# A change to a kernel

A Trainium2 kernel in Tile. Each change is traced through the code before it is run; then its result is given, and at the end why.

## The inputs

From the reference program:

~~~python
D_MODEL = 1024
BATCH = 1
SEQ = 1024
DEPTH = 1
DEC_BATCH = 1
DEC_SEQ = 32
PAST_LEN = 512
CHUNK = 64
N_HEADS = 16
HEAD_DIM = 64
ATTN_WIDTH = N_HEADS * HEAD_DIM
CONV_WIDTH = D_MODEL
CONV_K = 31
CONV_HIST = CONV_K - 1
Q_BLOCK = 128
EPS = 1e-6
OFF_Q = 0
OFF_K = OFF_Q + ATTN_WIDTH
OFF_V = OFF_K + ATTN_WIDTH
OFF_F = OFF_V + ATTN_WIDTH
OFF_GA = OFF_F + N_HEADS
OFF_UA = OFF_GA + ATTN_WIDTH
OFF_UB = OFF_UA + CONV_WIDTH
OFF_GB = OFF_UB + CONV_WIDTH
OFF_MA = OFF_GB + CONV_WIDTH
OFF_MB = OFF_MA + D_MODEL
IN_WIDTH = OFF_MB + D_MODEL
kernel_name = "fox_conformer_gated_hybrid_step"
_drawn_inputs = setup_inputs
def setup_inputs(seed: int = 0) -> dict:
    key = jax.random.key(seed)
    ks = jax.random.split(key, 20)
    nrm = lambda k, shape, scale: jax.random.normal(k, shape, jnp.float32) * scale
    return {
        "x_prompt": nrm(ks[0], (BATCH, SEQ, D_MODEL), 1.0),
        "x_sample": nrm(ks[1], (DEC_BATCH, DEC_SEQ, D_MODEL), 1.0),
        "cache_k": nrm(ks[2], (DEPTH, DEC_BATCH, PAST_LEN, N_HEADS, HEAD_DIM), 1.0),
        "cache_v": nrm(ks[3], (DEPTH, DEC_BATCH, PAST_LEN, N_HEADS, HEAD_DIM), 1.0),
        "cache_logf": jax.nn.log_sigmoid(nrm(ks[4], (DEPTH, DEC_BATCH, PAST_LEN, N_HEADS), 1.0) + 2.5),
        "state_conv": nrm(ks[5], (DEPTH, DEC_BATCH, CONV_HIST, CONV_WIDTH), 0.5),
        "norm_g": 1.0 + nrm(ks[6], (DEPTH, D_MODEL), 0.02),
        "w_in": nrm(ks[7], (DEPTH, D_MODEL, IN_WIDTH), D_MODEL ** -0.5),
        "b_f": jax.random.uniform(ks[8], (DEPTH, N_HEADS), jnp.float32, 1.0, 4.0),
        "q_g": 1.0 + nrm(ks[9], (DEPTH, HEAD_DIM), 0.02),
        "k_g": 1.0 + nrm(ks[10], (DEPTH, HEAD_DIM), 0.02),
        "w_dw": nrm(ks[11], (DEPTH, CONV_K, CONV_WIDTH), CONV_K ** -0.5),
        "b_dw": nrm(ks[12], (DEPTH, CONV_WIDTH), 0.02),
        "ln_g": 1.0 + nrm(ks[13], (DEPTH, CONV_WIDTH), 0.02),
        "ln_b": nrm(ks[14], (DEPTH, CONV_WIDTH), 0.02),
        "w_pa": nrm(ks[15], (DEPTH, ATTN_WIDTH, D_MODEL), ATTN_WIDTH ** -0.5),
        "w_pb": nrm(ks[16], (DEPTH, CONV_WIDTH, D_MODEL), CONV_WIDTH ** -0.5),
        "w_out": nrm(ks[17], (DEPTH, D_MODEL, D_MODEL), D_MODEL ** -0.5),
    }
def setup_inputs(seed=0):
    import zlib
    import numpy as np
    out = dict(_drawn_inputs(seed))
    spreads = {}
    factors = {'cache_logf': 6.42, 'q_g': 8.0, 'b_dw': 7.667, 'ln_g': 8.0, 'ln_b': 8.0}
    for name, (base, spread) in spreads.items():
        noise = np.random.default_rng([zlib.crc32(name.encode()), seed]).standard_normal(out[name].shape)
        drawn = base * np.exp(spread * noise) if base else spread * noise
        out[name] = __import__('jax').numpy.asarray(drawn.astype(out[name].dtype))
    for name, factor in factors.items():
        out[name] = (out[name] * factor).astype(out[name].dtype)
    return out
~~~

## The kernel

This version passes the check below. Parts that the changes do not touch are left out, as marked.

~~~python
from contextlib import ExitStack
import numpy as np
import concourse.bass as bass
import concourse.tile as tile
from concourse import mybir
F32 = mybir.dt.float32
F32R = mybir.dt.float32r
BF16 = mybir.dt.bfloat16
AF = mybir.ActivationFunctionType
ALU = mybir.AluOpType
AX = mybir.AxisListType
D = 1024
T = 1024
TS = 32
TT = T + TS
PAST = 512
H = 16
HD = 64
KT = 8
# ... lines 20 to 25 left out
R_U, R_V, R_T, R_S = 0.3, 0.25, 0.3, 0.15
HB = 264
HT = 2 * HB
# ... lines 29 to 32 left out
VC = 260
GROUPS = ("ua", "ub", "ga", "ma", "k", "q", "gb", "mb")
OUTW = ("pb", "pa", "out")
WIDX = {(g, f): i * 8 + f for i, g in enumerate(GROUPS + OUTW) for f in range(8)}
# ... lines 37 to 42 left out
def build(tc, xT, xt, wv, wf, ckT, cv, clT, stT, vec, cst, yT, kT, vO, lfO, cpT, csT):
# ... lines 44 to 46 left out
    def pool(name, bufs=1, stack=es, **kw):
# ... lines 48 to 56 left out
    s_g = {g: dram.tile([8, 128, TT], F32, name=f"s_{g}") for g in ("ma", "mb", "ga", "gb")}
# ... lines 58 to 67 left out
    def f32(ap):
        return ap.bitcast(F32)
    def load_raw(key, offset=2000):
        with tc.high_priority(offset=offset):
            rawp.append(rawp.pop(0))
            raw = rawp[-1].tile([128, KT, 128], F32, name="raw", tag="raw", bufs=1)
            nc.sync.dma_start(raw, wf[WIDX[key]])
        return raw
    def split_w(raw, offset=2000):
        with tc.high_priority(offset=offset):
            wh = wps[0].tile([128, KT, 128], F32R, name="wh", tag="wh")
            nc.scalar.copy(wh, raw)
            wl = wps[0].tile([128, KT, 128], F32R, name="wl", tag="wl")
            for k0, k1 in WSP:
                nc.gpsimd.tensor_sub(wl[:, k0:k1, :], raw[:, k0:k1, :], f32(wh[:, k0:k1, :]))
        return wh, wl
    def mms(ps, w, rh, rl, sl, kts=range(KT), first=True, last=True):
        wh, wl = w
        n, N = 0, 3 * len(kts)
        for kt in kts:
            for a, b in ((wh, rh), (wl, rh), (wh, rl)):
                nc.tensor.matmul(ps, a[:, kt, :], b(kt, sl), start=(first and n == 0), stop=(last and n == N - 1))
# ... lines 90 to 93 left out
    chores = []
    pace = {"tick": 0, "n": 0, "rate": 0.0, "credit": 0.0}
    def later(n, fn):
        pace["n"] += 1
        late.append((pace["tick"] + n, pace["n"], fn))
        late.sort(key=lambda e: e[:2])
    def beat():
        pace["tick"] += 1
        while late and late[0][0] <= pace["tick"]:
            late.pop(0)[2]()
        if taps or chores:
            pace["credit"] += pace["rate"]
        while pace["credit"] >= 0 and (taps or chores):
            if chores:
                cost, fn = chores.pop(0)
                fn()
            else:
                cost = taps.pop(0)() or 1.0
            pace["credit"] -= cost
# ... lines 113 to 138 left out
    xh = xp.tile([128, KT, TT], F32R, name="xh", tag="h")
    xl = xp.tile([128, KT, TT], F32R, name="xl", tag="l")
    X = lambda kt, sl: xh[:, kt, sl]
    XL = lambda kt, sl: xl[:, kt, sl]
# ... lines 143 to 147 left out
        def tile(self, *a, **k):
            self.n += 1
            return (pq if self.n % 5 == 4 else pjA).tile(*a, **k)
# ... lines 151 to 154 left out
    cvp = pool("cvp", 2, stack=pcv, side="right")
    pwp = ExitStack()
    wps.append(pool("wp", 2, stack=pwp, side="right"))
    rawp.append(wps[0])
# ... lines 159 to 170 left out
        with tc.high_priority(offset=3000):
# ... lines 172 to 202 left out
    def conv_taps(f):
# ... lines 204 to 216 left out
        taps.extend(items[:4] + pend + items[4:])
# ... lines 218 to 234 left out
    def u_steps(f, pj):
# ... lines 236 to 245 left out
        for g, ev in (("ub", ev_ub), ("ua", ev_ua)):
# ... lines 247 to 265 left out
    with tc.high_priority(offset=9000):
# ... lines 267 to 269 left out
        nc.sync.dma_start(raws[0], wf[WIDX["ub", 0]])
        nc.sync.dma_start(vec_t, vec)
        nc.sync.dma_start(raws[1], wf[WIDX["ua", 0]])
# ... lines 273 to 300 left out
    half = slice(0, D // 2), slice(D // 2, D)
# ... lines 302 to 311 left out
    def root(t0, nt):
        rs = rs9[:, t0:t0 + nt]
# ... lines 314 to 318 left out
    def scale(t, h, pool=False):
        r = rows(t)
        x, f = xtok[t][:r, half[h]], rs9[:r, t:t + 1]
# ... lines 322 to 326 left out
    def x_split(c, ws, u, jobs):
# ... lines 328 to 342 left out
        for kt in range(KT):
# ... lines 344 to 348 left out
            nc.scalar.mul(xh[:, kt, sl], pt[:, :n], vcol(V_NG, kt))
            nc.vector.scalar_tensor_tensor(xl[:, kt, sl], pt[:, :n], vcol(V_NG, kt), f32(xh[:, kt, sl]),
# ... lines 351 to 353 left out
            behind.append(lambda kt=kt: project(kt))
# ... lines 355 to 363 left out
    def low(i, p, eng):
# ... lines 365 to 368 left out
    squares(1, sl=half[0])
    squares(1, False, half[1], part)
    nc.vector.tensor_add(rs9[:, 1:2], rs9[:, 1:2], part)
    step = root(0, 2)
# ... lines 373 to 379 left out
    low(0, 0, nc.vector)
    steps_of = {}
    def rooted(t0, nt):
        steps_of[t0] = root(t0, nt)
# ... lines 384 to 388 left out
    plan.extend([("ub", 1), ("ua", 1)] + [("v", c) for c in range(4)] + [("ub", 2), ("ua", 2)])
    V, G = nc.vector, nc.gpsimd
    x_split(0, ws0, u0, {
        0: [lambda: low(1, 0, V), lambda: high(0, 1), lambda: low(0, 1, G)],
        1: [lambda: high(1, 1), lambda: low(1, 1, V), lambda: high(0, 2), lambda: low(0, 2, G)],
        2: [lambda: high(1, 2), lambda: low(1, 2, G), lambda: squares(2)],
# ... lines 395 to 413 left out
    rawp.extend(pool(f"rx{i}", 1, stack=prw, side="right") for i in range(2))
# ... lines 415 to 420 left out
    nc.vector.tensor_add(xsm, f32(xh[:, :, T:]), f32(xl[:, :, T:]))
    def split_v(c):
        wh2, wl2, raws2 = [], [], []
        for hf in range(2):
            with tc.high_priority(offset=1500):
                raw = vp.tile([128, 4, VC], F32, name="vraw", tag="vraw", bufs=2)
                nc.sync.dma_start(raw, wv[c, :, hf * 4:hf * 4 + 4, :])
                wh = vp.tile([128, 4, VC], F32R, name="vwh", tag="vwh", bufs=4)
                nc.scalar.copy(wh, raw)
                wl = vp.tile([128, 4, VC], F32R, name="vwl", tag="vwl", bufs=4)
                for k in (0, 2):
                    nc.gpsimd.tensor_sub(wl[:, k:k + 2, :], raw[:, k:k + 2, :], f32(wh[:, k:k + 2, :]))
            wh2.append(wh)
            wl2.append(wl)
            raws2.append(raw)
        def running():
# ... lines 437 to 441 left out
            pace["credit"] -= 1.3
            later(4, lambda: gathered(ps))
# ... lines 444 to 448 left out
            nc.vector.tensor_reduce(vs, v4.rearrange("p j n -> p n j"), axis=AX.X, op=ALU.add)
            nc.vector.tensor_copy(z[:TS, 8, 4 * c:4 * c + 4], vs[:, 256:])
            nc.sync.dma_start(vO[T:, 256 * c:256 * c + 256], vs[:, :256])
            nc.sync.dma_start(s_vs[:, 256 * c:256 * c + 256], vs[:, :256])
        later(14, running)
        return wh2, wl2
    pace["rate"] = R_U
    u_proj(1, pj)
    for c in range(4):
        if c == 2:
            while ("done", 0) not in sides:
                pump(1)
            def shifted():
                shift_of(sides["y", 0])
                taps[:0] = sums(0)
            later(6, shifted)
        pace["rate"] = R_V
        wh2, wl2 = split.pop(("v", c))
        for t in range(8):
            ps = pj.tile([128, 512], F32, name="pjv", tag="pj")
            n = 0
            for kt in range(KT):
                sl = slice(t * 128, t * 128 + 128)
                wh, wl = wh2[kt // 4][:, kt % 4, :], wl2[kt // 4][:, kt % 4, :]
                for a, b in ((xh[:, kt, sl], wh), (xl[:, kt, sl], wh), (xh[:, kt, sl], wl)):
                    nc.tensor.matmul(ps[:, :VC], a, b, start=(n == 0), stop=(n == 23))
                    n += 1
                beat()
            if t == 2:
                fetch()
            vf = vp.tile([128, 256], F32, name="vf", tag="vf", bufs=6)
            nc.scalar.copy(vf, ps[:, :256])
            vb = vp.tile([128, 4, 128], F32R, name="vb", tag="vb", bufs=5)
            nc.scalar.copy(vb[:, :, 0:64], ps[:, :256].rearrange("p (h d) -> p h d", h=4))
            nc.scalar.copy(z[:, t, 4 * c:4 * c + 4], ps[:, 256:260])
            nc.sync.dma_start(vO[t * 128:t * 128 + 128, 256 * c:256 * c + 256], vf)
            def low(ps=ps, vb=vb, t=t, c=c):
                nc.vector.tensor_sub(vb[:, :, 64:128], ps[:, :256].rearrange("p (h d) -> p h d", h=4),
                                     f32(vb[:, :, 0:64]))
                nc.sync.dma_start(s_v[t, :, 4 * c:4 * c + 4, :], f32(vb))
            later(3, low)
    pvw.close()
    pst = ExitStack()
    pt = pool("pt", 1, stack=pst)
    pw = pool("pw", 1, stack=pst)
    ptm = ExitStack()
    tm = pool("tm", 1, stack=ptm, side="right")
    t2 = [pt.tile([128, 4, HT], F32R, name=f"t2{a}") for a in "hl"]
    t3 = [pt.tile([128, 4, HT], F32R, name=f"t3{a}") for a in "hl"]
    t1f = tm.tile([128, 4, HT], F32, name="t1f")
    LO, HI = slice(0, HT), slice(HT, TT)
    def parts(dst, j, t, eng=None):
        nc.scalar.copy(dst[0][:, j, :], t)
# ... lines 502 to 509 stand in the diff
            (0.4, lambda: nc.vector.tensor_sub(b12, b12, b22)),
# ... lines 511 to 517 stand in the diff
        if e:
            pairs += [("ub", e, "ua", e)]
        if i == 5:
            pairs += [("gb", 4, "gb", 5)]
    pairs += [("gb", 6, "gb", 7)] + [("ga", f, "ga", f + 1) for f in range(0, 8, 2)]
    NP = len(pairs)
    BP = 56
    LEAD = 22
    W = {}
    S0 = [0]
    def at(t, fn):
        later(t - pace["tick"], fn)
    def raws_of(i):
        if i >= NP:
            return
        g, f, g2, f2 = pairs[i]
        with tc.high_priority(offset=2500):
            w = W[i] = {}
            for a, key in (("a", (g, f)), ("b", (g2, f2))):
                w[a] = pw.tile([128, KT, 128], F32, name="raw" + a, tag="raw" + a, bufs=2)
                nc.sync.dma_start(w[a], wf[WIDX[key]])
            w["a11"], w["a12"] = w["a"][:, 0:4, :], w["a"][:, 4:8, :]
            w["a21"], w["a22"] = w["b"][:, 0:4, :], w["b"][:, 4:8, :]
    def w_sum(i, dst, x, y, own=None):
        w = W[i]
        if own:
            w[dst] = pw.tile([128, 4, 128], F32, name=own, tag=own)
        else:
# ... lines 546 to 552 stand in the diff
            wl = pw.tile([128, 4, 128], F32R, name="swl", tag="swl", bufs=4)
            nc.gpsimd.tensor_sub(wl, raw, f32(wh))
        W[i][k] = wh, wl
    def prepare(i):
        if i >= NP:
            return
        s = S0[0] + i * BP
# ... lines 560 to 568 stand in the diff
    def x_block(k0, s):
        return tuple((lambda kt, c, a=a: a[:, k0 + kt, s.start + c * HB:s.start + c * HB + HB]) for a in (xh, xl))
    OPS = {"b11": x_block(0, LO), "t1": x_block(0, HI), "b21": x_block(4, LO), "b22": x_block(4, HI)}
    def t_op(name, t):
        OPS[name] = tuple((lambda kt, c, a=a: a[:, kt, c * HB:c * HB + HB]) for a in t)
    t_op("t2", t2)
    t_op("t3", t3)
    raws_of(0)
    raws_of(1)
    S0[0] = pace["tick"] + 6 * KT
    prepare(0)
    for j in range(4):
        chores.append((0.0, lambda j=j: t_build(j)))
    pace["rate"] = R_T
    u_proj(2, pj)
    assert pace["tick"] == S0[0]
    while chores:
        chores.pop(0)[1]()
    t1 = (xh[:, 0:4, HI], xl[:, 0:4, HI])
    for j in range(4):
        parts(t1, j, t1f[:, j, :])
    ptm.close()
    prw.close()
    pwp.close()
    pps.close()
    pt4 = pool("pt4", 1, stack=pst)
    ev = pool("ev", 1, stack=pst)
    psW = pool("psW", 1, stack=pst, space=PS)
    t4 = [pt4.tile([128, 4, HT], F32R, name=f"t4{a}") for a in "hl"]
    t_op("t4", t4)
    pfp = ExitStack()
    pkq = ExitStack()
# ... lines 601 to 607 stand in the diff
    def bank(tag="B"):
        return psW.tile([128, 2, 512], F32, name="ps" + tag, tag=tag)
    def two(ap):
        return ap.rearrange("p (c n) -> p c n", c=2)
    def tile_t():
        return ev.tile([128, HT], F32, name="t", tag="t", bufs=3)
    def mul_u(u, half, a, b):
        if half:
            nc.vector.tensor_mul(u[:, 30 + HT:30 + T], a[:, :T - HT], b[:, :T - HT])
            nc.vector.tensor_mul(u[:, 60 + T:60 + T + TS], a[:, T - HT:], b[:, T - HT:])
        else:
            nc.vector.tensor_mul(u[:, 30:30 + HT], a, b)
    class Gates:
        def __init__(self, s, g, f, g2, f2):
            self.rows = (g, f), (g2, f2)
            self.fn = AF.Silu if g[0] == "g" else None
        def block(self, r, half, put):
            t = tile_t()
            put(t)
            g, f = self.rows[r]
            if self.fn is not None:
                nc.scalar.activation(t, t, self.fn)
            nc.sync.dma_start(s_g[g][f, :, HI if half else LO], t)
        def c11(self, b):
            t = tile_t()
            if self.fn is None:
                nc.scalar.copy(two(t), b)
            else:
                nc.scalar.activation(two(t), b, self.fn)
            g, f = self.rows[0]
            nc.sync.dma_start(s_g[g][f, :, LO], t)
    class Inputs:
        def __init__(self, s, g, f, g2, f2):
            self.f = f
            self.kept = {}
        def block(self, r, half, put):
            if not half:
                self.u = u = u_tile(self.f)
                put(u[:, 30:30 + HT])
                nc.vector.tensor_mul(u[:, 30:30 + HT], u[:, 30:30 + HT], self.sig)
                return
            t = tile_t()
            put(t)
            if r:
                self.ua = t
                return
            nc.scalar.activation(t, t, AF.Sigmoid)
            def end():
                mul_u(self.u, 1, self.ua, t)
                u_done(self.f)
            later(3, end)
        def c11(self, b):
            self.sig = tile_t()
            nc.scalar.activation(two(self.sig), b, AF.Sigmoid)
    class Keys:
        def __init__(self, s, g, f, g2, f2):
            self.f, self.s = f, s
            self.n = {}
        def tile(self, r):
            if r not in self.n:
                self.n[r] = kqps[0].tile([128, TT], F32, name="qn", tag=f"qn{r}")
            return self.n[r]
        def block(self, r, half, put):
            sl = HI if half else LO
            put(self.tile(r)[:, sl])
            self.norm(r, half)
        def c11(self, b):
            nc.scalar.copy(two(self.tile(0)[:, LO]), b)
            self.norm(0, 0)
        def norm(self, r, half):
            f, qn = self.f, self.tile(r)
            gv, dst, smp = (qg8, s_q, qs_t) if r else (vec_t[:, V_KG:V_KG + 1], s_k, ks_t)
# ... lines 680 to 690 stand in the diff
                nc.vector.tensor_sub(s[0], s[2], f32(s[1]))
            def root():
                pm = bank()
                for c in range(2):
# ... lines 695 to 701 stand in the diff
                nc.vector.scalar_tensor_tensor(qn[:, sl], qn[:, sl], gv, s[2], op0=ALU.mult, op1=ALU.mult)
            def out():
                nc.scalar.copy(s[1][:, :n], qn[:, o:o + n])
                nc.gpsimd.tensor_sub(s[0][:, :n], qn[:, o:o + n], f32(s[1][:, :n]))
                nc.sync.dma_start(dst[0, f * 128:(f + 1) * 128, o:o + n], f32(s[1][:, :n]))
                nc.sync.dma_start(dst[1, f * 128:(f + 1) * 128, o:o + n], f32(s[0][:, :n]))
                if not r:
# ... lines 709 to 715 stand in the diff
        s = S0[0] + i * BP
        assert pace["tick"] == s
        prepare(i + 1)
        at(s + 34, lambda: raws_of(i + 2))
        p = KIND.get(pairs[i][0], Gates)(s, *pairs[i])
        ps = {}
        kept = {}
        def p1_out():
            kept["v"] = ev.tile([128, HT], F32, name="v", tag="v")
            nc.scalar.copy(two(kept["v"]), ps[0])
        def n2_out():
            kept["n"] = ev.tile([128, HT], F32, name="n", tag="n")
            nc.vector.tensor_sub(two(kept["n"]), ps[1], two(kept["v"]))
        def v3_out():
            nc.vector.tensor_add(two(kept["v"]), ps[2], two(kept["n"]))
        def c22(t):
            nc.vector.tensor_sub(two(t), two(kept["v"]), ps[3])
        def c21(t):
            nc.vector.tensor_add(two(t), ps[2], two(kept["n"]))
# ... lines 735 to 743 stand in the diff
                ps[b] = bank("ABCD"[b])[:, :, :HB]
            for c in range(2):
                for kt in range(4):
                    for n, (a, x) in enumerate(((wh, oh), (wl, oh), (wh, ol))):
                        nc.tensor.matmul(ps[b][:, c, :], a[:, kt, :], x(kt, c), start=(first and kt == 0 and n == 0),
                                         stop=(kt == 3 and n == 2), skip_group_check=not first)
                    beat()
        del W[i]
    NZ = 9 * H
    zf = z.rearrange("p a b -> p (a b)")
    def small(name):
        return fps[0].tile([128, NZ], F32, name=name, tag=name)
    def log_sigmoid():
        fps.append(pool("fp", 1, stack=pfp, side="right"))
        lf = fps[0].tile([128, 9, H], F32, name="lf")
        lff = lf.rearrange("p a b -> p (a b)")
        az, ee, s2, ac = small("az"), small("ee"), small("s2"), small("ac")
        V = nc.vector
        ops = [
            lambda: V.tensor_add(z, z, vec_t[:, V_BF:V_BF + H].unsqueeze(1).broadcast_to([128, 9, H])),
            lambda: (V.scalar_tensor_tensor(az, zf, -1.0, zf, op0=ALU.mult, op1=ALU.max),
                     nc.scalar.activation(ee, az, AF.Exp, scale=-1.0)),
            lambda: V.tensor_scalar(ac, ee, 2.0, None, op0=ALU.add),
            lambda: V.reciprocal(ac, ac),
            lambda: V.tensor_mul(ee, ee, ac),
            lambda: V.tensor_mul(s2, ee, ee),
            lambda: V.tensor_scalar(ac, s2, 1.0 / 17, None, op0=ALU.mult),
        ]
        for m in range(7, 0, -1):
            ops.append(lambda m=m: V.scalar_tensor_tensor(ac, ac, 1.0 / (2 * m + 1), s2, op0=ALU.add, op1=ALU.mult))
        ops += [
            lambda: V.scalar_tensor_tensor(ac, ac, 1.0, ee, op0=ALU.add, op1=ALU.mult),
            lambda: V.tensor_scalar(az, zf, 0.0, None, op0=ALU.min),
            lambda: (V.scalar_tensor_tensor(lff, ac, -2.0, az, op0=ALU.mult, op1=ALU.add),
                     nc.sync.dma_start(lfO, lff)),
        ]
        chores.extend([(0.3, op) for op in ops])
        sides["lf"] = lf
    def forget_sums():
        lf = sides["lf"]
        lfT = fps[0].tile([H, TT], F32, name="lfT")
        def turned(c):
            pt = bank()[:, 0, :]
            for t in range(4 * c, min(4 * c + 4, 9)):
                r = 128 if t < 8 else TS
                nc.tensor.transpose(pt[:H, (t % 4) * 128:(t % 4) * 128 + r], lf[:r, t, :], ident[:r, :r])
            w = min(512, TT - c * 512)
            nc.vector.tensor_copy(lfT[:, c * 512:c * 512 + w], pt[:H, :w])
            if c == 2:
                forget_rows(lfT)
        for c in range(3):
            later(8 * c, lambda c=c: turned(c))
    def forget_rows(lfT):
# ... lines 797 to 814 left out
        def out():
# ... lines 816 to 819 left out
            for i, rw in enumerate((ch, cl)):
# ... lines 821 to 825 left out
        chores.extend(ops + [(0.0, out)])
    def to_keys():
        while chores:
            chores.pop(0)[1]()
        pfp.close()
        kqps.append(pool("kqp", 1, stack=pkq, side="right"))
    def tables_again():
        sides["tables"] = nc.scalar.preload_act_table_set("exp_and_others")
    def layernorm():
        shift = sides["shift"]
        def over_channels(acc, half):
            pm = bank()[:, :, :HB]
            for c in range(2):
                o = half * HT + c * HB
                nc.tensor.matmul(pm[:, c, :], ones_f, acc[:, o:o + HB], start=True, stop=True)
            return pm
        def means(half):
            sl = HI if half else LO
            nc.scalar.mul(two(mean[:, sl]), over_channels(mean, half), 1.0 / D)
        def spread(half):
            sl = HI if half else LO
            t = tile_t()
            nc.scalar.activation(t, mean[:, sl], AF.Square)
            pm = over_channels(rstd, half)
            nc.vector.scalar_tensor_tensor(two(rstd[:, sl]), pm, 1.0 / D, two(t), op0=ALU.mult, op1=ALU.subtract)
            nc.vector.tensor_scalar(rstd[:, sl], rstd[:, sl], EPS, None, op0=ALU.add)
        def root(half):
            sl = HI if half else LO
            v, y, w = rstd[:, sl], tile_t(), tile_t()
            nc.scalar.activation(y, v, AF.Ln)
            nc.scalar.activation(y, y, AF.Exp, scale=-0.5)
            nc.vector.tensor_copy(w, v)
            newton(v, w, y)
            nc.vector.tensor_add(mean[:, sl], mean[:, sl], shift[:, sl])
        return [lambda f=f, h=h: f(h) for f in (means, spread, root) for h in range(2)]
    class Head:
        def __init__(self, h):
            self.h = h
        def load(self):
            h = self.h
            hp = self.pool = hps[h % 2]
            self.q = [hp.tile([n, T], F32R, name=a, tag=a, bufs=1) for a, n in (("QA", 68), ("QB", 128), ("KA", 68),
                                                                        ("KB", 128))]
            QA, QB, KA, KB = self.q
            hs = slice(64 * h, 64 * h + 64)
            nc.sync.dma_start(f32(QB[0:64]), s_q[1, hs, :])
            nc.sync.dma_start(f32(QB[64:128]), s_q[0, hs, :])
            nc.sync.dma_start(f32(KB[0:64]), s_k[0, hs, :])
            nc.sync.dma_start(f32(KB[64:128]), s_k[1, hs, :])
            nc.sync.dma_start(f32(QA[0:64]), s_q[0, hs, :])
            nc.sync.dma_start(f32(QA[64:68]), s_aq[h])
            nc.sync.dma_start(f32(KA[0:64]), s_k[0, hs, :])
            nc.sync.dma_start(f32(KA[64:68]), s_ak[h])
            if h == 0:
                self.load_v()
        def load_v(self):
            h = self.h
            self.V = self.pool.tile([128, 8, 128], F32R, name="V", tag="V", bufs=1)
            nc.sync.dma_start(f32(self.V), s_v[:, :, h, :].rearrange("b t d -> t b d"))
    p2 = ExitStack()
    pcl = ExitStack()
    hps, cps = [], []
    heads = [Head(h) for h in range(H)]
# ... lines 889 to 897 stand in the diff
    def ln_begin():
        taps.extend(pend)
        pend.clear()
        print('taps left', len(taps))
# ... lines 902 to 908 stand in the diff
        pcv.close()
        hps.append(pool("hp0", 1, stack=p2, side="right"))
        heads[0].load()
        cps.append(pool("cpl", 2, stack=pcl, side="right"))
    def c_tile(f, t):
        b = {}
        def load():
            b["y"], b["g"] = y, g = [cps[0].tile([128, TT], F32, name=a, tag=a) for a in ("y3", "g3")]
            nc.sync.dma_start(y, s_y[f])
            nc.sync.dma_start(g, s_g["gb"][f])
        def norm():
            nc.vector.tensor_sub(b["y"], b["y"], mean)
            nc.vector.tensor_mul(b["y"], b["y"], rstd)
        def silu():
            nc.scalar.activation(b["y"], b["y"], AF.Silu, bias=vcol(V_LNB, f), scale=vcol(V_LNG, f))
# ... lines 924 to 934 stand in the diff
        products(i)
    while late:
        pace["tick"] += 1
        while late and late[0][0] <= pace["tick"]:
            late.pop(0)[2]()
    assert not taps and not chores
    tables_again()
    order.close()
    pcl.close()
    pst.close()
    es.enter_context(tc.manual_schedule(engines={E.PE}))
    wps[:] = [pool("wpB", 2)]
    rawp[:] = wps
    pq = pool("pq", 1, space=PS)
    sg = pool("sg")
    psS = pool("psS", 2, stack=p2, space=PS)
    psT = pool("psT", 3, stack=p2, space=PS)
    hps.append(pool("hp1", 1, stack=p2, side="right"))
    ap = pool("ap", 2, stack=p2, side="right")
    c_h = xp.tile([128, KT, TT], F32R, name="c_h", tag="h")
    c_l = xp.tile([128, KT, TT], F32R, name="c_l", tag="l")
    def c_half(f):
        c = ap.tile([128, TT], F32, name="c3", tag="c3")
        nc.sync.dma_start(c, s_y[f])
        nc.scalar.copy(c_h[:, f, :], c)
        nc.gpsimd.tensor_sub(c_l[:, f, :], c, f32(c_h[:, f, :]))
    def pb_steps(f):
        def ev(c, sl, ps):
            t = sg.tile([128, CH], F32, name="smb", tag="smb", bufs=3)
            nc.sync.dma_start(t, s_g["mb"][f, :, sl])
            with tc.issue_after(sides["tables"].ins):
                nc.scalar.activation(t, t, AF.Tanh, scale=0.5)
            nc.vector.scalar_tensor_tensor(t, t, 1.0, ps, op0=ALU.add, op1=ALU.mult)
            nc.sync.dma_start(s_ya[f, :, sl], t)
        return steps(("pb", f), lambda kt, sl: c_h[:, kt, sl], lambda kt, sl: c_l[:, kt, sl], pq, ev)
    def filler():
        for f in range(8):
            yield from pb_steps(f)
    flow = filler()
    plan.extend(("pb", f) for f in range(1, 8))
    left = [8 * 24]
    def fill(n, whole=False):
        for _ in range(n):
            left[0] -= 1
            if next(flow, None) and not whole:
                break
    class Sample:
        def __init__(self, g):
            self.g = g
        def load(self):
            g = self.g
            self.kc = kc = ap.tile([128, 2, PAST], F32, name="kc", tag="kc", bufs=1)
            nc.sync.dma_start(kc, ckT[2 * g:2 * g + 2].rearrange("a p n -> p a n"))
# ... lines 988 to 992 left out
        def scores(self):
            g, kc, pf = self.g, self.kc, self.pf
            ps = psS.tile([128, 2, 512], F32, name="psS", tag="S")
            for j in range(4):
                rows = slice(64 * (j % 2), 64 * (j % 2) + 64)
                q = qs_t[rows, 2 * g + j // 2, :]
                nc.tensor.matmul(ps[32 * j:32 * j + 32, 0, :], q, kc[rows, j // 2, :], start=True, stop=True)
# ... lines 1000 to 1011 left out
        def turn(self):
            pf = self.pf
            self.pts = pts = ap.tile([128, 7, 128], F32, name="pts", tag="kc", bufs=1)
# ... lines 1015 to 1035 left out
    class Block:
        def __init__(self, head, i):
            self.head, self.i = head, i
        def scores(self):
            i = self.i
            QA, QB, KA, KB = self.head.q
            nk = (i + 1) * 128
            qsl = slice(i * 128, i * 128 + 128)
            ps = psS.tile([128, 2, 512], F32, name="psS", tag="S")
            nb = 1 if nk <= 512 else 2
            w = nk // nb
            wm = max(w, 256)
            for b in range(nb):
                ksl = slice(b * w, b * w + wm)
                nc.tensor.matmul(ps[:, b, :wm], QB[:, qsl], KB[:, ksl], start=True, stop=False)
                nc.tensor.matmul(ps[:, b, :wm], QA[:, qsl], KA[:, ksl], start=False, stop=True)
            diag = ps[:, nb - 1, w - 128:w]
            nc.vector.tensor_add(diag, diag, cmask)
            nm = ap.tile([128, 3], F32, name="nm", tag="nm", bufs=6)
            nc.vector.tensor_reduce(nm[:, 0:1], ps[:, :nb, :w], axis=AX.XY, op=ALU.max, negate=True)
            self.P = P = ap.tile([128, T], F32, name="P", tag="P", bufs=LA)
            with tc.issue_after(sides["tables"].ins):
                nc.scalar.activation(P[:, :nk].rearrange("p (b w) -> p b w", b=nb), ps[:, :nb, :w], AF.Exp,
                                     bias=nm[:, 0:1], accum_out=nm[:, 1:2])
            nc.vector.reciprocal(nm[:, 2:3], nm[:, 1:2])
            nc.gpsimd.tensor_scalar(P[:, :nk], P[:, :nk], nm[:, 2:3], 1.0, op0=ALU.mult, op1=ALU.mult)
        def turn(self):
            i, P = self.i, self.P
            if i % 2 == 0:
                tg = f"{(i // 2) % 2}"
                pth, ptl = [ap.tile([128, i + 2, 256], F32R, name=a, tag=a + tg, bufs=1) for a in ("pth", "ptl")]
                nc.gpsimd.memset(f32(pth[:, i + 1, 0:128]), 0.0)
                nc.gpsimd.memset(f32(ptl[:, i + 1, 0:128]), 0.0)
                self.head.p = pth, ptl
            self.p = self.head.p
            pth, ptl = self.p
            qo = slice((i % 2) * 128, (i % 2) * 128 + 128)
            for u in range((i + 4) // 4):
                nj = min(4, i + 1 - 4 * u)
                pt = psT.tile([128, 512], F32, name="ptr2", tag="T")
                for j in range(nj):
                    nc.tensor.transpose(pt[:, 128 * j:128 * j + 128],
                                        P[:, 128 * (4 * u + j):128 * (4 * u + j) + 128], ident)
                p3 = pt[:, :128 * nj].rearrange("p (j q) -> p j q", j=nj)
                js = slice(4 * u, 4 * u + nj)
                nc.scalar.copy(pth[:, js, qo], p3)
                nc.vector.tensor_sub(ptl[:, js, qo], p3, f32(pth[:, js, qo]))
        def values(self):
            if self.i % 2 == 0:
                return
            c, e = self.i // 2, self.head.h % 2
            pth, ptl = self.p
            V, ot = self.head.V, self.head.ot
            njb = 2 * c + 2
            po = psT.tile([128, 512], F32, name="po", tag="T")
            for j in range(njb):
                nc.tensor.matmul(po[:, :256], V[:, j, :], pth[:, j, :], start=(j == 0), stop=False)
                nc.tensor.matmul(po[:, :256], V[:, j, :], ptl[:, j, :], start=False, stop=(j == njb - 1))
            osl = slice(c * 256, c * 256 + 256)
            own = slice(64 * e, 64 * e + 64)
            oth = slice(64 - 64 * e, 128 - 64 * e)
            nc.scalar.copy(ot[own, osl], po[oth, :256])
# ... lines 1098 to 1104 stand in the diff
                    nc.sync.dma_start(s_o[self.head.h // 2, :, :T], ot)
    seq = []
    for h in heads:
        seq += [Block(h, i) for i in range(8)]
        if h.h - 1 in SAT:
            seq.insert(len(seq) - 7, Sample(SAT.index(h.h - 1)))
    def start(b):
        if getattr(b, "i", 1) == 0:
            h = b.head
            if h.h % 2 == 0:
                h.ot = heads[h.h + 1].ot = ap.tile([128, T], F32, name="ot", tag="ot", bufs=2)
# ... lines 1116 to 1123 stand in the diff
        if n + LA < len(seq):
            start(seq[n + LA])
        if n + LA + 2 < len(seq) and getattr(seq[n + LA + 2], "i", 1) == 0:
# ... lines 1127 to 1135 stand in the diff
            heads[seq[n - 2].head.h + 1].load_v()
    for b in seq[-2:]:
        if pending(b):
            b.values()
    while left[0] > 24:
        fill(1)
    p2.close()
    p3 = ExitStack()
    pj3 = pool("pj3", 7, stack=p3, space=PS)
    pap = pool("pap", 1, stack=p3, side="right")
    ah = pap.tile([128, KT, TT], F32R, name="ah", tag="h")
    al = pap.tile([128, KT, TT], F32R, name="al", tag="l")
    class Banks3:
        n = 0
        def tile(self, *a, **k):
            self.n += 1
            return (pq if self.n % 8 == 0 else pj3).tile(*a, **k)
    pjC = Banks3()
    sg2 = pool("sg2", 4, stack=p3, side="right")
    bg = pool("bg", 5, stack=p3, side="right")
    rawp.extend(pool(f"rw{i}", 1, stack=p3, side="right") for i in range(2))
    def big(name):
        return bg.tile([128, TT], F32, name=name, tag="big")
    gs = sg2.tile([128, 8, TS], F32, name="gs", bufs=1)
    nc.sync.dma_start(gs, s_g["ga"][:, :, T:].rearrange("f p n -> p f n"))
    nc.vector.tensor_mul(os_t, os_t, gs)
    def a_half(f):
        a = big("a3")
        nc.sync.dma_start(a[:, :T], s_o[f, :, :T])
        nc.vector.tensor_copy(a[:, T:], os_t[:, f, :])
        nc.scalar.copy(ah[:, f, :], a)
        nc.vector.tensor_sub(al[:, f, :], a, f32(ah[:, f, :]))
    for f in range(8):
        a_half(f)
    fill(24, True)
    def outproj(g, rh, rl, mk):
        w = split_w(load_raw((g, 0)))
        pss = [pjC.tile([128, CH], F32, name="pj", tag="pj") for _ in range(3)]
        for kt in range(KT):
            for c in range(3):
                mms(pss[c], w, rh, rl, csl(c), range(kt, kt + 1), kt == 0, kt == KT - 1)
        ev = mk(0)
        with tc.high_priority(offset=4000):
            for c in range(3):
                ev(c, csl(c), pss[c])
        for f in range(1, 8):
            proj((g, f), rh, rl, pjC, mk(f))
    mh = xp.tile([128, KT, TT], F32R, name="mh", tag="h")
    ml = xp.tile([128, KT, TT], F32R, name="ml", tag="l")
    def mk_pa(f):
        sma, yb = big("sma"), big("yb")
        nc.sync.dma_start(sma, s_g["ma"][f])
        nc.scalar.activation(sma, sma, AF.Tanh, scale=0.5)
        nc.sync.dma_start(yb, s_ya[f])
# ... lines 1190 to 1210 left out
def layouts(x_prompt, x_sample, cache_k, cache_v, cache_logf, state_conv, norm_g, w_in, b_f, q_g, k_g,
# ... lines 1212 to 1217 left out
    W = a["w_in"][0]
    off = {"q": 0, "k": D, "v": 2 * D, "f": 3 * D, "ga": 3 * D + H, "ua": 4 * D + H, "ub": 5 * D + H,
           "gb": 6 * D + H, "ma": 7 * D + H, "mb": 8 * D + H}
    def tiles(w):
        return w.reshape(8, 128, 8, 128).transpose(2, 1, 0, 3)
    ws = [W[:, off[g]:off[g] + D] for g in GROUPS] + [a["w_pb"][0], a["w_pa"][0], a["w_out"][0]]
    wf = c(np.concatenate([tiles(w) for w in ws], axis=0))
    wvv = W[:, off["v"]:off["v"] + D].reshape(8, 128, 4, 256)
    wvf = W[:, off["f"]:off["f"] + H].reshape(8, 128, 4, 4)
# ... lines 1227 to 1274 left out
~~~

## The check

Each version is built for the chip and then run in the instruction-level simulator with its race detector on. The run must end, and the outputs must be finite and agree with the reference within bounds. A version can fail by a data race, a semaphore race, a deadlock, NaN or inf, wrong values, a read of memory that it has not written, or a refusal by the build. The simulator fills memory that was never written with NaN and refuses most reads of bytes that still belong to an earlier tile. Tile gives a tile its slot at its first write; tiles of one tag take their slots in the order in which the code first writes them, while other ready work may be reordered; a deadlock over slots is found when the kernel is built.

## Change 1, to the kernel above

~~~diff
--- before.py
+++ after.py
@@ -502,8 +502,9 @@
         (eng or nc.vector).tensor_sub(dst[1][:, j, :], t, f32(dst[0][:, j, :]))
     def t_build(j):
         b11, b12, b22 = [tm.tile([128, HT], F32, name=a, tag=a, bufs=2) for a in ("b11", "b12", "b22")]
-        for b, k, s in ((b11, j, LO), (b12, j, HI), (b22, 4 + j, HI)):
-            nc.gpsimd.tensor_add(b, f32(xh[:, k, s]), f32(xl[:, k, s]))
+        for b, k in ((b12, j), (b22, 4 + j)):
+            nc.gpsimd.tensor_add(b, f32(xh[:, k, HI]), f32(xl[:, k, HI]))
+        nc.vector.tensor_add(b11, f32(xh[:, j, LO]), f32(xl[:, j, LO]))
         t1 = t1f[:, j, :]
         chores.extend([
             (0.4, lambda: nc.vector.tensor_sub(t1, b11, b12)),
@@ -511,7 +512,7 @@
             (0.4, lambda: (parts(t3, j, b12), nc.vector.tensor_add(b22, b22, t1))),
             (0.4, lambda: parts(t2, j, b22)),
         ])
-    pairs = [("ub", 3, "ua", 3), ("gb", 0, "gb", 1), ("gb", 2, "gb", 3)]
+    pairs = [("gb", 0, "gb", 1), ("ub", 3, "ua", 3), ("gb", 2, "gb", 3)]
     for i, e in enumerate((4, 5, 0, 6, 0, 7, 0, 0)):
         m = "ma" if i < 4 else "mb"
         pairs += [("k", i, "q", i), (m, 2 * i % 8, m, 2 * i % 8 + 1)]
@@ -546,7 +547,7 @@
             w[dst] = w[y]
         nc.vector.tensor_add(w[dst], w[x], w[y])
     def w_split(i, k):
-        raw = W[i][PROD[k][0]]
+        raw = W[i][prods(i)[k][0]]
         with tc.high_priority(offset=2000):
             wh = pw.tile([128, 4, 128], F32R, name="swh", tag="swh", bufs=4)
             nc.scalar.copy(wh, raw)
@@ -560,9 +561,11 @@
         at(s - 30, lambda: w_sum(i, "s1", "a21", "a22", "s1"))
         at(s - 27, lambda: w_sum(i, "s2", "s1", "a11", "s2"))
         at(s - 24, lambda: w_sum(i, "s3", "a11", "a21"))
-        at(s + 23, lambda: w_sum(i, "s4", "s2", "a12"))
+        at(s + (23 if i else 16), lambda: w_sum(i, "s4", "s2", "a12"))
         for k in range(7):
             at(s + 8 * k - LEAD, lambda k=k: w_split(i, k))
+    def prods(i):
+        return PROD if i else PROD[:5] + (PROD[6], PROD[5])
     PROD = (("a11", "b11", 0, True, True), ("s2", "t2", 1, True, True), ("s3", "t3", 2, True, True),
             ("s1", "t1", 3, True, True), ("a12", "b21", 0, False, True), ("a22", "t4", 2, False, True),
             ("s4", "b22", 3, False, True))
@@ -601,7 +604,7 @@
     fps, kqps = [], []
     def t4_build(j):
         b, c = [ev.tile([128, HT], F32, name="t", tag="t", bufs=3) for _ in range(2)]
-        nc.gpsimd.tensor_add(b, f32(xh[:, 4 + j, LO]), f32(xl[:, 4 + j, LO]))
+        nc.vector.tensor_add(b, f32(xh[:, 4 + j, LO]), f32(xl[:, 4 + j, LO]))
         nc.vector.tensor_add(c, f32(t2[0][:, j, :]), f32(t2[1][:, j, :]))
         nc.vector.tensor_sub(b, b, c)
         parts(t4, j, b)
@@ -680,11 +683,11 @@
             sl = HI if half else LO
             o = sl.start
             n = T - HT if half else HT
-            t0 = self.s + {(1, 1): 36, (0, 0): 62, (1, 0): 72, (0, 1): 97}[r, half]
+            t0 = self.s + {(1, 1): 36, (0, 0): 62, (1, 0): 72, (0, 1): 82}[r, half]
             s = []
             def square():
-                s.extend(kqps[0].tile([128, HT], F32R, name=a, tag=a, bufs=2) for a in ("sa", "sb"))
-                s.append(kqps[0].tile([128, HT], F32, name="sf", tag="sf", bufs=2))
+                s.extend(kqps[0].tile([128, HT], F32R, name=a, tag=a, bufs=3) for a in ("sa", "sb"))
+                s.append(kqps[0].tile([128, HT], F32, name="sf", tag="sf", bufs=1))
                 nc.scalar.activation(s[2], qn[:, sl], AF.Square)
                 nc.scalar.copy(s[1], s[2])
             def low():
@@ -695,7 +698,7 @@
                     cs = slice(c * HB, c * HB + HB)
                     nc.tensor.matmul(pm[:, c, :HB], bones, s[1][:, cs], start=True, stop=False)
                     nc.tensor.matmul(pm[:, c, :HB], bones, s[0][:, cs], start=False, stop=True)
-                s[2] = ri = kqps[0].tile([128, HT], F32, name="sf", tag="sf", bufs=2)
+                s[2] = ri = kqps[0].tile([128, HT], F32, name="sf", tag="sf", bufs=1)
                 nc.scalar.activation(two(ri), pm[:, :, :HB], AF.Ln, bias=eps_t, scale=1.0 / HD)
                 nc.scalar.activation(ri, ri, AF.Exp, scale=-0.5)
             def scaled():
@@ -709,7 +712,7 @@
                     nc.sync.dma_start(kT[f, :, sl], qn[:, sl])
                 if half:
                     nc.gpsimd.tensor_scalar(smp[:, f, :], qn[:, T:TT], 1.0, 1.0, op0=ALU.mult, op1=ALU.mult)
-            for d, fn in ((0, square), (3, low), (15, root), (20, scaled), (24, out)):
+            for d, fn in ((0, square), (3, low), (15 if (r, half) == (1, 1) else 22, root), (22 if (r, half) == (1, 1) else 28, scaled), (32, out)):
                 at(t0 + d, fn)
     KIND = {"k": Keys, "ub": Inputs}
     def products(i):
@@ -735,9 +738,9 @@
         def c12(t):
             nc.vector.tensor_sub(two(t), ps[3], two(kept["n"]))
         for t, fn in ((9, p1_out), (18, n2_out), (26, v3_out), (34, lambda: p.block(1, 1, c22)),
-                      (42, lambda: p.c11(ps[0])), (50, lambda: p.block(1, 0, c21)), (58, lambda: p.block(0, 1, c12))):
+                      (42, lambda: p.c11(ps[0])), (50 if i else 58, lambda: p.block(1, 0, c21)), (58 if i else 50, lambda: p.block(0, 1, c12))):
             at(s + t, fn)
-        for k, (wn, xn, b, first, last) in enumerate(PROD):
+        for k, (wn, xn, b, first, last) in enumerate(prods(i)):
             wh, wl = W[i].pop(k)
             oh, ol = OPS[xn]
             if first:
@@ -889,9 +892,9 @@
     ones_f = cvp.tile([128, 128], F32, name="ones_f", tag="ones", bufs=1)
     pace["rate"] = 0.0
     for j in range(4):
-        later(6 + 5 * j, lambda j=j: t4_build(j))
+        later(4 + 7 * j, lambda j=j: t4_build(j))
     s = S0[0]
-    at(s + 28, lambda: pace.update(rate=R_S, credit=0.0))
+    at(s + 32, lambda: pace.update(rate=R_S, credit=0.0))
     at(s + 36, log_sigmoid)
     at(s + BP + 36, forget_sums)
     at(s + 3 * BP + 26, to_keys)
@@ -902,7 +905,7 @@
         pump(len(taps))
     lns = s + (NP - 5) * BP
     at(lns + 18, ln_begin)
-    for n, d in enumerate((22, 30, 40, 50, 58, 66)):
+    for n, d in enumerate((36, 44, 80, 88, 94, 102)):
         at(lns + d, lambda n=n: ln[n]())
     def to_heads():
         pkq.close()
@@ -924,11 +927,11 @@
         def out():
             nc.vector.tensor_mul(b["y"], b["y"], b["g"])
             nc.sync.dma_start(s_y[f], b["y"])
-        for d, fn in ((0, load), (24, norm), (32, silu), (38, out)):
+        for d, fn in ((0, load), (20, norm), (27, silu), (31, out)):
             at(t + d, fn)
-    at(lns + 74, to_heads)
+    at(lns + 106, to_heads)
     for f in range(8):
-        c_tile(f, lns + 76 + 22 * f)
+        c_tile(f, lns + 108 + 20 * f)
     nc.vector.memset(ones_f, 1.0)
     ln = layernorm()
     for i in range(NP):
@@ -1098,7 +1101,7 @@
             nc.vector.tensor_add(ot[own, osl], ot[own, osl], po[own, :256])
             if e == 1:
                 if c == 0:
-                    self.head.g = ap.tile([128, T], F32, name="ga", tag="kc", bufs=1)
+                    self.head.g = ap.tile([128, T], F32, name="ga", tag="ga", bufs=1)
                     nc.sync.dma_start(self.head.g, s_g["ga"][self.head.h // 2, :, :T])
                 nc.vector.tensor_mul(ot[:, osl], ot[:, osl], self.head.g[:, osl])
                 if c == 3:
@@ -1116,8 +1119,6 @@
         b.scores()
     def pending(b):
         return isinstance(b, Sample) or b.i % 2
-    for f in range(8):
-        c_half(f)
     for b in seq[:LA]:
         start(b)
     for n, b in enumerate(seq):
@@ -1127,9 +1128,13 @@
             seq[n + LA + 2].head.load()
         if n + LA + 3 < len(seq) and isinstance(seq[n + LA + 3], Sample):
             seq[n + LA + 3].load()
-        if n >= 16:
-            fill(1 + n % 2)
+        if n % 2 == 0 and n < 16:
+            c_half(n // 2)
+        if n >= 18:
+            fill(1)
         b.turn()
+        if n >= 18 and n % 2:
+            fill(1)
         if n >= 2 and pending(seq[n - 2]):
             seq[n - 2].values()
         if n >= 2 and getattr(seq[n - 2], "i", 0) == 7 and seq[n - 2].head.h + 1 < H:
~~~

### Trace

1. The hunks in order.
 - `t_build`: the b11 sum moves from gpsimd to vector (tags b11, b12, b22, bufs=2).
 - `pairs`: ("gb",0,"gb",1) becomes pair 0 and ("ub",3,"ua",3) pair 1.
 - `w_split`, `prepare`, `prods`: pair 0 swaps products 5 and 6, and its s4 sum moves from s+23 to s+16.
 - `t4_build`: one sum moves to vector, and its ticks go from 6+5j to 4+7j.
 - `Keys.norm`: (0,1) starts at 82, sa/sb get 3 slots, sf gets 1, and root, scaled and out move.
 - `products`: c21 and c12 swap ticks in pair 0.
 - The pace start, layernorm, `to_heads` and `c_tile` ticks move.
 - Head gate: tag "kc" becomes "ga", bufs=1, 4096 bytes.
 - `c_half` is spread over n=0..14, and `fill` starts at n=18.

2. `t_build`. Does b11 have a writer before `tensor_sub(t1, b11, b12)`? The vector sum is issued inside `t_build`, and the subtraction is a chore appended after it. The operands are fp32 in SBUF, legal on VectorE. The HI half is overwritten by `parts(t1, ...)` only after the chores drain, so b12 and b22 read the old bytes.

3. Product order of pair 0. One product is 2 x 4 beats, 8 ticks. Products 0 to 4 fill ticks 0-40 on banks A, B, C, D, A. Product 5 is now s4 x b22 into D at 40-48, and product 6 is a22 x t4 into C at 48-56.
 - c12 reads `ps[3]` at 50 and c21 reads `ps[2]` at 58. Both follow their accumulation.
 - c22 reads D at 34, after product 3 and before product 5, as it needs to.
 - `kept["v"]` is last read at 34 and `kept["n"]` at 58. Pair 1 writes new ones at 65 and 74.
 - Pair 1 first writes bank C at 72, after 58.
 The start flag belongs to products 0 to 3. Products 5 and 6 use separate tiles and have first=False, so neither clears the other's written bits.

4. Weights of pair 0. `w_sum` puts s4 over a12 in place. Is a12 still wanted? Its split (k=4) runs at s+32-22 = s+10, and the sum at s+16. The s4 split (k=5) is at s+18, after the sum. The a22 split (k=6) is at s+26, before `raws_of(2)` refills the raw slot at s+34. `s2` is rewritten for pair 1 at s+56-27 = s+29, after the s4 sum. `w_split` and `products` both index through `prods(i)`, so the keys agree. `prods` is defined before `prepare(0)` is called.

5. t4. Builds run at s+4, 11, 18, 25. The first reader is now product 6 at s+48, so all four slices are written before it. Each build takes two of three "t" slots and finishes with both; the first other user is c22 at s+34.

6. Pair swap. Pair 0 is `Gates`, whose blocks are independent of order, so c12 before c21 is harmless. `Inputs` keeps the old order in pair 1: ua at 34, sig at 42, u at 50, t at 58, end at 61. That is three "t" tiles. u_done(3) is a pair later, but `ln_begin` flushes all taps. The conv's own lines are partly left out; its u tiles have two slots and the next write (f=4) is in pair 5, far later.

7. log_sigmoid. Its 17 chores at cost 0.3 and rate 0.15 need about 34 ticks from s+36. One tap of cost about 1 ahead of them adds a few ticks, giving roughly s+75. `turned(0)` reads lf at s+92. Some tap costs are left out, but the start slipped only 4 ticks.

8. Keys, the sf tag with one slot. Per pair:
 - (1,1): square 36, low 39, root 51, scaled 58, out 68.
 - (0,0): 62, 65, 84, 90, 94.
 - (1,0): 72, 75, 94, 100, 104.
 - (0,1): 82, 85, 104, 110, 114.
 The sf tiles live 36-39, 51-58, 62-65, 72-75, 82-85, 84-90, 94-100, 104-110. One pair overlaps: root of (0,0) first writes its sf at 84, while the square's sf of (0,1), written at 82, is read by `low` at 85. Is this a deadlock? The Ln on ScalarE must wait for the later-written subtraction `tensor_sub(s[0], s[2], f32(s[1]))`. That subtraction needs s[2] and s[1], both written at 82, ahead of the Ln, and an sa slot.

9. Is the sa slot free? sa lives 39-68, 65-94, 75-104, 85-114. At 85 the holders are (0,0) and (1,0), so the third slot, left at 68, is free. The subtraction depends on nothing behind the Ln, and ready work may be scheduled past the blocked one. No cycle, only a short stall. With two sa slots it would have needed `out` at 94, behind the blocked root; the third slot cuts that. sb at 82 likewise finds a third slot. The next Keys pair starts at least 112 later, first square at 148 against the last out at 114.

10. Bank B in root, reduced to ticks within a pair: 51, 28, 38, 48. The product's B is live 8-18. Layernorm uses B at 36, 44, then 80 and 88, which are 24 and 32 of the next pair. All lie between n2_out and the next product 1.

11. Tail of phase 2. k7 is pair NP-7, so its last out is lns+2. ln_begin is at lns+18 and means start at 36; roots at 94 and 102 precede `to_heads` at 106, which closes cvp. c_tile 0 normalises at 128. gb 6/7 is stored by lns+58, before the loads. The y3/g3 life is 31 ticks at a 20-tick pitch with two slots: f=2 loads at 148, f=0 ends at 139. f=7 ends at lns+279, within 280.

12. Attention phase. The last `c_half` is at n=14 and the first fill at n=18, so each c_h slice has its writer before `pb` reads it in TensorE's manual order. xh's readers are all earlier. Fills from n=18 differ by a few, and the closing loop and `fill(24, True)` drain the rest; `next(flow, None)` tolerates exhaustion. The gate tile no longer shares with kc and pts, which removes slot waits.

13. Space. kqp grows by 2 x 2112 - 2112 = 2112 bytes and ap by 4096. The ap phase is heavy: 67584 for h/l, 20480 for wpB, 40960 for the heads, 28672 for pth/ptl, and more. LA, pf and the constants are left out, so the total cannot be formed. This stays an open risk of refusal.

14. Weighing. No printed line yields a fault. The riskiest new access is the single sf slot at ticks 82-85, closed by the third sa/sb slots and by both inputs of `low` being written at 82. The remaining doubt is the 4096 bytes of "ga". The forecast is a pass.

Verdict before the run: it passes the check (chance of passing: 77 in 100).

### Result

The version deadlocked.

~~~text
DeadlockException: Deadlock detected!
Tile u_3949 (needed by I-3950, InstMemset from kernel.py::227) is waiting for a slot of tag 'u' (without tag= or offset=, a tile's tag is its name) of pool 'cvp' (bufs=2); all of that tag's slots are held by u_2095, u_2880.
Tile b11_2122 (needed by I-2127, InstTensorTensor from kernel.py::507) is waiting for a slot of tag 'b11' (without tag= or offset=, a tile's tag is its name) of pool 'tm' (bufs=2); all of that tag's slots are held by b11_2110, b11_2116.
Tile rawa_2536 (needed by I-2537, InstDMACopy from kernel.py::539) is waiting for a slot of tag 'rawa' (without tag= or offset=, a tile's tag is its name) of pool 'pw' (bufs=2); all of that tag's slots are held by rawa_2087, rawa_2091.
Tile rawb_2538 (needed by I-2539, InstDMACopy from kernel.py::539) is waiting for a slot of tag 'rawb' (without tag= or offset=, a tile's tag is its name) of pool 'pw' (bufs=2); all of that tag's slots are held by rawb_2089, rawb_2093.
Tile b12_2123 (needed by I-2125, InstTensorTensor from kernel.py::506) is waiting for a slot of tag 'b12' (without tag= or offset=, a tile's tag is its name) of pool 'tm' (bufs=2); all of that tag's slots are held by b12_2111, b12_2117.
Tile b22_2124 (needed by I-2126, InstTensorTensor from kernel.py::506) is waiting for a slot of tag 'b22' (without tag= or offset=, a tile's tag is its name) of pool 'tm' (bufs=2); all of that tag's slots are held by b22_2112, b22_2118.
If the tiles on a line above must be live at the same time, raise bufs= for their tag or give some of them another tag.
  line 1276, in kernel: with tile.TileContext(nc, schedule_with_timeline_sim=True) as tc:
~~~

## Trying a fix

Tile b11_2122 is the third b11, first written by I-2127 on VectorE at line 507. Its two slots are held by b11_2110 and b11_2116, from t_build(0) and t_build(1). The four t_build calls are queued before any of the chores they append, so all four sums precede the first tensor_sub(t1, b11, b12), the only reader that frees a slot. The change moved the b11 sum onto VectorE, the reader's engine. VectorE is likely held to program order here by the left-out stack that order.close() ends, so I-2127 blocks its own release. The waits on b12_2123, b22_2124, rawa_2536, rawb_2538 and u_3949 then follow from the stopped VectorE. A repair can issue each b11 sum after the previous read. Placing it in the subtraction's chore keeps it on VectorE and costs no bytes, unlike four slots.

~~~diff
--- before.py
+++ after.py
@@ -505,8 +505,8 @@
         for b, k in ((b12, j), (b22, 4 + j)):
             nc.gpsimd.tensor_add(b, f32(xh[:, k, HI]), f32(xl[:, k, HI]))
-        nc.vector.tensor_add(b11, f32(xh[:, j, LO]), f32(xl[:, j, LO]))
         t1 = t1f[:, j, :]
         chores.extend([
-            (0.4, lambda: nc.vector.tensor_sub(t1, b11, b12)),
+            (0.4, lambda: (nc.vector.tensor_add(b11, f32(xh[:, j, LO]), f32(xl[:, j, LO])),
+                           nc.vector.tensor_sub(t1, b11, b12))),
             (0.4, lambda: nc.vector.tensor_sub(b12, b12, b22)),
             (0.4, lambda: (parts(t3, j, b12), nc.vector.tensor_add(b22, b22, t1))),
~~~

Each b11 sum now stands directly before its only reader, so the third write follows two completed reads in VectorE order. GpSimd may wait for b12 or b22 slots without stopping VectorE. Bytes, chore costs and values stay the same, and the LO columns are not overwritten. The remaining risk is a fault hidden behind this one: the single sf slot if ScalarE is ordered too. A pass is more likely than not. Chance of passing: 70 in 100.

The patched version passed the check.

The pass confirms that writing each b11 sum after the reads that free its slot removes the deadlock. The patch cures it and keeps the sum on VectorE. That VectorE is held to program order was a guess at left-out lines, marked "likely". That the other waits "then follow from the stopped VectorE" is an inference that the pass fits. The run settles nothing about the chip.

## Why change 1 failed

The deciding rule comes from the code's `bufs=2` and the message: a third tile of a tag waits at its first write until a holder's last reader is done, so that reader must not sit behind the waiting write on an engine held to program order. The kernel before the change also wrote four builds at once, but all their sums were on gpsimd, so VectorE was free to run the releases.

On a chip. The build stops while the instructions are being ordered, so no program exists and nothing reaches a chip.

The trace in hindsight. Step 2 went wrong. It wrote "the subtraction is a chore appended after it" and took this only as proof that b11 is written before it is read. It did not run j=0 to 3 against `bufs=2`, nor follow `chores.append((0.0, lambda j=j: t_build(j)))` through `beat`.

Step 9 leaned on "ready work may be scheduled past the blocked one". The printed rule says only that other ready work may be reordered, so it cannot close a wait whose release is written later on the same engine when that engine is held to program order. For sf the blocked Ln is on ScalarE and the release, `tensor_sub(s[0], s[2], f32(s[1]))`, is on VectorE. The patched version keeps that layout and passes, so it was no fault there.

Step 14 is false as well where it says "No printed line yields a fault": the lines of `t_build`, its queueing and its two slots point to this one.

The counts of steps 7, 8, 10, 11 and 13 hold.

To carry over. When a change moves the first write of a multi-buffered tile to another engine, run the deferred queue in its real order and check that the reads freeing each slot are not written later on that same engine than the write that waits for it.
